# A change to a kernel

A Trainium2 kernel in raw Bass. Each change is traced through the code before it is run; then its result is given, and at the end why.

## The inputs

From the reference program:

~~~python
D_MODEL = 1024
BATCH = 1
SEQ = 128
DEPTH = 2
DEC_BATCH = 1
DEC_SEQ = 256
PAST_LEN = 128
GRID_W = 64
D_CONV = 512
CONV_K = 31
N_HEADS = 8
QK_NOPE = 64
QK_ROPE = 32
QK_DIM = QK_NOPE + QK_ROPE
V_DIM = 64
Q_LORA = 256
KV_LORA = 128
N_GROUPS = 4
EXPERTS_PER_GROUP = 4
N_EXPERTS = N_GROUPS * EXPERTS_PER_GROUP
TOP_K_IN_GROUP = 2
D_EXPERT = 256
ROPE_BASE = 10000.0
Q_BLOCK = 128
EPS = 1e-6
IN_W = 2 * D_CONV + Q_LORA + KV_LORA + QK_ROPE + 2 * D_MODEL
kernel_name = 'hybrid_conv_mla_hmoe_diffusion_step'
~~~

The reference program's inputs, by name, type and shape:

~~~text
x_prompt: float32 [1, 128, 1024]
x_sample: float32 [1, 256, 1024]
cache_ckv: float32 [1, 2, 128, 128]
cache_krope: float32 [1, 2, 128, 32]
c: float32 [1, 1024]
c_ctx: float32 [1024]
w_ada: float32 [2, 1024, 6144]
b_ada: float32 [2, 6144]
norm1: float32 [2, 1024]
w_in: float32 [2, 1024, 3488]
q_lora_norm: float32 [2, 256]
w_uq: float32 [2, 256, 768]
kv_lora_norm: float32 [2, 128]
w_ukv: float32 [2, 128, 1024]
q_norm: float32 [2, 96]
k_norm: float32 [2, 96]
w_o: float32 [2, 512, 1024]
conv_dw: float32 [2, 31, 512]
conv_dw_b: float32 [2, 512]
conv_ln_g: float32 [2, 512]
conv_ln_b: float32 [2, 512]
w_pw2: float32 [2, 512, 1024]
w_out: float32 [2, 1024, 1024]
norm2: float32 [2, 1024]
w_group: float32 [2, 1024, 4]
b_group: float32 [2, 4]
w_expert: float32 [2, 1024, 16]
b_expert: float32 [2, 16]
w1: float32 [2, 16, 1024, 256]
w3: float32 [2, 16, 1024, 256]
w2: float32 [2, 16, 256, 1024]
~~~

## The kernel

This version passes the check below. Parts that the changes do not touch are left out, as marked.

~~~python
from contextlib import ExitStack
import numpy as np
import concourse.bass as bass
from concourse import mybir
F32 = mybir.dt.float32
I32 = mybir.dt.int32
F32R = mybir.dt.float32r
ALU = mybir.AluOpType
ACT = mybir.ActivationFunctionType
AX_X = mybir.AxisListType.X
P = 128
LAYERS = 2
D = 1024
KD = D // P
CTX, LAT, PAST = 128, 256, 128
TOK = CTX + LAT
TT = TOK // P
# ... lines 18 to 24 left out
H, NOPE, ROPE, VD = 8, 64, 32, 64
QK = NOPE + ROPE
NF = ROPE // 4
QL, KVL = 256, 128
LAT_W = QL + KVL + ROPE
# ... lines 30 to 37 left out
Z_W = U_W - 2 * HALF
Z_LAT = CTX + HALF
UNIT = 2048
SLOTS = 6
ADA_UNITS = 6 * D * KD // UNIT
ADA_FIRST = 2 * D * KD // UNIT
# ... lines 44 to 46 left out
ADA_AHEAD = 3
ADA_BANK = 7
# ... lines 49 to 51 left out
def pre_stream(l):
    ada = iter([("ada", n) for n in range(ADA_FIRST, ADA_UNITS)])
# ... lines 54 to 79 left out
PRE = [[e for e in pre_stream(l) if l < LAYERS - 1 or e[0] != "next"] for l in range(LAYERS)]
PRE_AT = [{e: n for n, e in enumerate(units)} for units in PRE]
# ... lines 82 to 87 left out
SPLIT = [e for e in PRE[0] if e[0] in ("lat", "glu", "gate", "wo", "pw2", "wout")]
SPLIT_AT = {e: n for n, e in enumerate(SPLIT)}
PRE_SPLITS = len(SPLIT)
EARLY_SPLITS = SPLIT_AT[("wo", 0)]
MOE_PLACES = 4
def place_of(n):
    if SPLIT_AT[("gate", 0)] <= n < EARLY_SPLITS:
        return (n - SPLIT_AT[("gate", 0)]) % 2
    return (n - EARLY_SPLITS + 2) % 3 if n >= EARLY_SPLITS else n % 3
# ... lines 97 to 113 left out
C_ID, C_ONE, C_TRI, C_SLOT, C_FOLD, C_ROPE, C_ORD, C_ADA = 0, 128, 256, 384, 512, 544, 544 + 64, 544 + 68
# ... lines 115 to 121 left out
BACK_BANKS = (2, 3, 6, 7, 0, 1, 4, 5)
# ... lines 123 to 139 left out
def adas_after(l, kind, c):
    n = PRE_AT[l][(kind, c)] + 1
    out = []
    while n < PRE_UNITS[l] and PRE[l][n][0] in ("ada", "next"):
        out.append(PRE[l][n])
# ... lines 145 to 156 left out
TURN_BANKS = (3, 4, ADA_BANK)
# ... lines 158 to 171 left out
        if i in WO_AHEAD:
            out.append(("wo", WO_AHEAD[i]))
    return out
def pre_jobs():
    jobs = []
    def add(name, index, taker, bank=None):
        if bank is None:
            bank = add.next
            add.next = (add.next + 1) % add.banks
# ... lines 181 to 186 stand in the diff
        add("glu_a", c, "dve")
        add("glu_b", c, "act")
        if c == LATT_AFTER:
            for n in range(3):
                add("latT", n, "dve")
    for j in range(QUADS):
        add("cpart", j, "act")
# ... lines 194 to 208 left out
    for kind, n in attention_steps():
        if kind == "scores":
            add("s", n, "act", SCORE_BANKS[n % 3])
        elif kind == "turn":
            add("pT", n, "act" if n % 2 else "dve", TURN_BANKS[n % 3])
        elif kind == "weigh" and n % TT == TT - 1:
            add("oT", n // TT, "dve", 5 + n // TT % 2)
    add.next, add.banks = 0, ADA_BANK
# ... lines 217 to 226 left out
    add("ss", 1, "act", 3)
# ... lines 228 to 244 left out
def build(nc, wpre, wmoe, x0, cond, par_in, const_in, x_out, ckv_out, kr_out):
    ctx = ExitStack()
    with ctx:
        def sem(name):
            return ctx.enter_context(nc.semaphore(name))
# ... lines 250 to 276 left out
        amp = place("amp", 2 * KD * 2).rearrange("p (w c s) -> p w c s", w=2, c=KD)
        rs_at = region(Z_W)
        rs = place("rs", Z_W, at=rs_at)
# ... lines 280 to 287 left out
        eps = place("eps", 2)
        counts = place("counts", 2 * LAYERS + 1, I32)
        rounds, before = counts[0:1, 0:LAYERS], counts[0:1, LAYERS:2 * LAYERS + 1]
# ... lines 291 to 322 left out
        w_hi = [place(f"w_hi{n}", UNIT, F32R, at=places_at + 4 * 2 * UNIT * n) for n in range(2)]
        w_lo = [place(f"w_lo{n}", UNIT, F32R, at=places_at + 4 * (2 * n + 1) * UNIT) for n in range(2)]
# ... lines 325 to 371 left out
        lat_r = sm(6)
# ... lines 373 to 410 left out
        ps = ctx.enter_context(nc.psum_tensor("ps", [P, 8, 512], F32))
        ident = const[:, C_ID:C_ID + P]
        ones = const[:, C_ONE:C_ONE + P]
# ... lines 414 to 423 left out
        def slot(s, n=1):
            return ring[:, s * UNIT:(s + n) * UNIT]
# ... lines 426 to 439 left out
        split_hi = sem("split_hi")
        split_lo = sem("split_lo")
        split_used = sem("split_used")
# ... lines 443 to 455 left out
        sum_hi_done = sem("sum_hi_done")
        hrow_hi_done = sem("hrow_hi_done")
        hT_hi_done = sem("hT_hi_done")
        hg_hi_done = sem("hg_hi_done")
        y_hi_done = sem("y_hi_done")
        layer_set = sem("layer_set")
# ... lines 462 to 468 stand in the diff
        squared = sem("squared")
        sq_summed = sem("sq_summed")
        head_summed = sem("head_summed")
        head_rooted = sem("head_rooted")
        qk_ready = sem("qk_ready")
        conv_done = sem("conv_done")
# ... lines 475 to 502 left out
        x_moe = sem("x_moe")
# ... lines 504 to 506 left out
        def pre_slot(l, n):
            return (PRE_BASE[l] + n) % SLOTS
        def value_of(eng, e):
            return e if isinstance(e, int) else eng.snap(e)
        def moe_slot(l, m):
            return pre_slot(l, PRE_UNITS[l] + m)
# ... lines 513 to 526 left out
        def wait_full(eng, l, name, index=0):
            eng.wait_ge(psum_full, l * len(FULL_JOBS) + (FULL[(name, index)] + 1))
        def wait_taken(eng, l, name, index=0):
            who, n = TAKEN[(name, index)]
            eng.wait_ge(taken[who], l * N_TAKEN[who] + (n + 1))
# ... lines 532 to 537 left out
        def ps_of(name, index=0):
            return ps[:, JOBS[JOB[(name, index)]][2], :]
        def splits_before(eng, l, done):
            return value_of(eng, l * PRE_SPLITS + done * PAIR_UNITS)
        def wait_made(eng, base, n):
            eng.wait_ge(split_lo, base + (n + 2))
        def make_hi(eng, l, base, use16, n):
            at = PRE_AT[l][SPLIT[n]]
            eng.wait_ge(w_landed[pre_slot(l, at)], use16 + turns_in(l, at))
            earlier = [m for m in range(EARLY_SPLITS if n >= EARLY_SPLITS else 0, n) if place_of(m) == place_of(n)]
            if earlier:
                eng.wait_ge(split_used, base + (earlier[-1] + 1))
            nc.scalar.activation(w_hi[place_of(n)], slot(pre_slot(l, at)), ACT.Copy).then_inc(split_hi, 1)
        def make_lo(eng, l, base, n):
            eng.wait_ge(split_hi, base + (n + 1))
            nc.vector.tensor_tensor(w_lo[place_of(n)], slot(pre_slot(l, PRE_AT[l][SPLIT[n]])),
                                    w_hi[place_of(n)].bitcast(F32), ALU.subtract).then_inc(split_lo, 1)
        def lower(out, whole, leading):
            return nc.vector.tensor_tensor(out, whole, leading.bitcast(F32), ALU.subtract)
        block = ctx.enter_context(nc.Block())
        @block.sync
        def _(sp):
# ... lines 560 to 563 left out
            for l in range(LAYERS):
                done = rounds_before(sp, l)
                base = splits_before(sp, l, done)
                raw_base = PRE_BASE[l] - l * PRE_SPLITS
                def wait_read(n):
                    e = PRE[l][n]
                    if e in SPLIT_AT:
                        sp.wait_ge(split_lo, base + (SPLIT_AT[e] + 2))
                    else:
                        sp.wait_ge(raw_used, raw_base + sum(e not in SPLIT_AT for e in PRE[l][:n + 1]))
                for n in range(PRE_UNITS[l]):
                    if n >= SLOTS:
                        wait_read(n - SLOTS)
                    elif l > 0:
                        sp.wait_ge(split_lo, base + (n - SLOTS + 2))
                    sp.dma_start(slot(pre_slot(l, n)), wpre[PRE_BASE[l] + n]).then_inc(w_landed[pre_slot(l, n)], 16)
                def experts(i, pair, layers_first=False):
                    split_base = splits_before(sp, l, i)
                    for m in range(PAIR_UNITS):
# ... lines 583 to 585 left out
                        else:
                            sp.wait_ge(split_lo, split_base + (PRE_SPLITS + m - SLOTS + 2))
                        sp.dma_start(slot(at), wmoe[l, pair, m]).then_inc(w_landed[at], 16)
# ... lines 589 to 599 left out
            total = rounds_before(sp, LAYERS)
            for c in range(0, KD, 2):
                sp.wait_ge(x_moe, total * KD + (c + 2))
                sp.dma_start(x_out[:, c:c + 2, :], x[:, c:c + 2, :]).then_inc(x_stored, 16)
            sp.wait_ge(x_stored, 16 * KD // 2)
            sp.wait_ge(ckv_stored, 32 * LAYERS)
        @block.gpsimd
# ... lines 607 to 613 stand in the diff
                pool.wait_ge(loaded, 32)
                nc.gpsimd.tensor_tensor(conv_diag, fold.unsqueeze(1).broadcast_to([P, TAPS, QUAD]),
                                        dw[:, 0, :].unsqueeze(2).broadcast_to([P, TAPS, QUAD]), ALU.mult
                                        ).then_inc(taps_spread, 1)
                wait_taken(pool, l, "latT", 2)
                pool.dma_start(ckv_out[l], ckvT[:, 0:CTX]).then_inc(ckv_stored, 16)
                pool.dma_start(kr_out[l], kr[:, 0, :]).then_inc(ckv_stored, 16)
# ... lines 621 to 629 left out
        def _(pe):
            mm = nc.tensor.matmul
            held = []
            def first(ins):
                if held:
                    ins.then_inc(held.pop(0), 1)
                return ins
            def transposes(out, srcs):
                for n, src in enumerate(srcs):
                    m = nc.tensor.transpose(out[:, n * P:(n + 1) * P], src, ident)
                    if n == 0 and len(srcs) > 1:
                        first(m)
                return m
            def product(out, lhs, rhs):
                n = len(lhs)
                for i in range(n):
                    m = mm(out, lhs[i], rhs[i], start=(i == 0), stop=(i == n - 1))
                    if i == 0 and n > 1:
                        first(m)
                return m
            def split_product(out, lhs, rhs, start=True, stop=True, await_chunk=None):
                n = len(lhs)
                for i, ((lh, ll), (rh, rl)) in enumerate(zip(lhs, rhs)):
                    if await_chunk is not None:
                        await_chunk(i)
                    for j, (a, b) in enumerate(((lh, rh), (lh, rl), (ll, rh))):
                        m = mm(out, a, b, start=(start and i == 0 and j == 0), stop=(stop and i == n - 1 and j == 2))
                        if i == 0 and j == 0:
                            first(m)
                return m
            def ada_rows_of(w, u, units):
                w = v3(w, KD)
                at = COND_AT - 2 * u
                for c in range(2):
                    for j in range(4):
                        m = mm(ps[32 * j:32 * j + 32, ADA_BANK, 0:ADA_COLS], condp[:, 2 * j + c, at:at + 32], w[:, 2 * j + c, :],
# ... lines 666 to 669 left out
            def ada_columns(batches):
                pe.wait_ge(ada_taken, batches)
                for c in range(2):
                    m = mm(ps[:, ADA_BANK, c * 32:(c + 1) * 32], ada_rows[:, c * P:(c + 1) * P], fold, start=True, stop=True)
                    if c == 0:
                        first(m)
# ... lines 676 to 678 left out
            for l in range(LAYERS):
                done = rounds_before(pe, l)
                base = splits_before(pe, l, done)
                base16 = landed16(pe, done)
                def begin(name, index=0, source=None):
                    j = JOB[(name, index)]
                    bank = JOBS[j][2]
                    earlier = [(n, i) for n, i, b, _ in JOBS[:j] if b == bank][-1:] + ([source] if source else [])
                    last = {TAKEN[e][0]: e for e in sorted(earlier, key=lambda e: TAKEN[e][1])}
                    for e in last.values():
                        wait_taken(pe, l, *e)
                    return ps[:, bank, :]
                def raw_unit(kind, c):
                    at = PRE_AT[l][(kind, c)]
                    pe.wait_ge(w_landed[pre_slot(l, at)], base16 + turns_in(l, at))
                    return slot(pre_slot(l, at))
                def split_unit(kind, c, chunks, width=None):
                    n = SPLIT_AT[(kind, c)]
                    wait_made(pe, base, n)
                    used = chunks * width if width else UNIT
                    hi, lo = (v3(a[place_of(n)][:, 0:used], chunks) for a in (w_hi, w_lo))
                    return lambda a, b: [(hi[:, d, a:b], lo[:, d, a:b]) for d in range(chunks)]
                def pairs(hi, lo, chunks, a, b):
                    return [(hi[:, d, a:b], lo[:, d, a:b]) for d in range(chunks)]
                def first_rows(b, k):
                    if k == 0:
                        pe.wait_ge(adaT_taken, b)
                    m = ada_rows_of(raw_unit("first", k * FIRST_STEPS + b), k, 2)
# ... lines 707 to 709 left out
                def ada(entry):
                    kind, n = entry
                    first_unit, end = ADA_PARTS[kind]
                    w = raw_unit(kind, n)
                    if n == first_unit:
                        pe.wait_ge(adaT_taken, batches_before(l, kind))
                        if kind == "next":
                            wait_taken(pe, l, "pT", max(i for i in range(SCORES) if TURN_BANKS[i % 3] == ADA_BANK))
                        else:
                            pe.wait_ge(x_moe, done * KD + (BACK_BANKS.index(ADA_BANK) + 1))
                    m = ada_rows_of(w, n - first_unit, end - first_unit)
                    if n == end - 1:
                        m.then_inc(ada_full, 1)
# ... lines 723 to 743 stand in the diff
                    for b in range(1, FIRST_STEPS):
                        first_rows(b, 0)
                        first_rows(b, 1)
                        ada_columns(b + 1)
                        latent(2 * b - 2, outs)
                        latent(2 * b - 1, outs)
# ... lines 750 to 759 stand in the diff
                        if c == LAT_ADA:
                            for e in adas_after(l, "lat", 1):
                                ada(e)
                tokens = pairs(h_hi, h_lo, KD, 0, TOK)
                for c in range(KC):
                    w = split_unit("glu", c, KD)
                    for half, name in enumerate(("glu_a", "glu_b")):
                        out = begin(name, c)
                        split_product(out[:, 0:TOK], w(half * P, (half + 1) * P), tokens).then_inc(psum_full, 1)
                    held.append(split_used)
                    for e in adas_after(l, "glu", c):
                        ada(e)
                    if c == LATT_AFTER:
                        for n in range(3):
                            out = begin("latT", n, source=("lat", TT - 1))
                            transposes(out, [cq[:, t, n * P:(n + 1) * P] if n < 2 else ckv[:, t, :] for t in range(TT)]
                                       ).then_inc(psum_full, 1)
                outs = [begin("cpart", j, source=("glu_a", 0)) for j in range(QUADS)]
                pe.wait_ge(taps_spread, l + 1)
                settle(pe)
                for tap in range(TAPS):
                    for j in range(QUADS):
                        rows, cols = slice(QUAD * j, QUAD * (j + 1)), slice(QUAD * (tap % QUADS), QUAD * (tap % QUADS + 1))
                        m = mm(outs[j][cols, 0:Z_W], conv_diag[rows, tap, :], u[rows, 0, tap:tap + Z_W],
                               start=(tap < QUADS), stop=(tap >= TAPS - QUADS))
                        if tap == TAPS - 1:
                            m.then_inc(psum_full, 1)
                w = raw_unit("uq", 0)
                for j in range(2 * TT):
                    t, half = divmod(j, 2)
                    out = begin("q", j, source=("latT", 1))
                    n = H * QK // 2
                    product(out[:, 0:n], [cqT[:, c, t * P:(t + 1) * P] for c in range(2)],
                            [w[:, c * H * QK + half * n:c * H * QK + (half + 1) * n] for c in range(2)]
                            ).then_inc(psum_full, 1)
                held.append(raw_used)
                w = raw_unit("ukv", 0)
                for t in range(KT):
                    for half, name in enumerate(("k", "v")):
                        out = begin(name, t, source=("latT", 2))
                        product(out[:, 0:512], [ckvT[:, t * P:(t + 1) * P]], [w[:, half * 512:(half + 1) * 512]]
                                ).then_inc(psum_full, 1)
                held.append(raw_used)
                out = begin("csum")
                wait_taken(pe, l, "cpart", QUADS - 1)
                for j in range(QUADS):
                    m = mm(out[QUAD * j:QUAD * (j + 1), 0:Z_W], fold, conv_parts[:, j, :], start=True, stop=True)
                m.then_inc(psum_full, 1)
                for c in range(KD):
                    w = split_unit("gate", c, KD)
                    for half in range(2):
                        out = begin("gate", 2 * c + half)
                        split_product(out[:, 0:TOK], w(half * P, (half + 1) * P), tokens).then_inc(psum_full, 1)
# ... lines 813 to 818 left out
                product(out[:, 0:Z_W], [ones] * KC, [z[:, c, :] for c in range(KC)]).then_inc(psum_full, 1)
                for n, (name, tiles) in enumerate((("qT", TT), ("kT", KT))):
                    pe.wait_ge(qk_ready, l * 2 + (n + 1))
                    for hd in range(H):
                        out = begin(name, hd)
                        transposes(out[0:QK, :], [q[:, t, hd, :] if n == 0 else k[:, t, hd, :] for t in range(tiles)]
                                   ).then_inc(psum_full, 1)
                    if n == 0:
                        out = begin("var")
                        pe.wait_ge(z_squared, l + 1)
                        product(out[:, 0:Z_W], [ones] * KC, [u[:, c, HALF:HALF + Z_W] for c in range(KC)]
                                ).then_inc(psum_full, 1)
                        ada_columns(batches_before(l, "ada") + 1)
                def scores(i):
# ... lines 833 to 836 left out
                    product(out[:, 0:n], [qT[0:QK, hd, t * P:(t + 1) * P]], [keys]).then_inc(psum_full, 1)
                def turn_probs(i):
                    hd, t = score_of(i)
                    out = begin("pT", i)
                    if TURN_BANKS[i % 3] == ADA_BANK and i < 3:
                        pe.wait_ge(adaT_taken, batches_before(l, "ada") + 1)
# ... lines 843 to 845 left out
                    m.then_inc(psum_full, 1)
                def weigh(n):
# ... lines 848 to 857 left out
                    m.then_inc(psum_full if t == TT - 1 else pv_done, 1)
                def wo_ahead(c):
                    n = SPLIT_AT[("wo", 0)]
                    hi, lo = (v3(a[place_of(n)], 4) for a in (w_hi, w_lo))
                    a, b = c * P, (c + 1) * P
                    if c == 0:
                        wait_made(pe, base, n)
# ... lines 865 to 870 left out
                hi, lo = (v3(a[place_of(n)], 4)[:, 3, :] for a in (w_hi, w_lo))
                wait_taken(pe, l, "oT", 3)
                for c in range(4):
                    a, b = c * P, (c + 1) * P
                    split_product(ps_of("wo", c)[:, 0:TOK], [(hi[:, a:b], lo[:, a:b])], pairs(oT_hi, oT_lo, 4, 0, TOK)[3:],
                                  start=False).then_inc(psum_full, 1)
# ... lines 877 to 879 left out
                def widen(name, n, rhs, await_first=None):
                    w = split_unit(name, n, len(rhs))
                    for c in range(4):
# ... lines 883 to 885 left out
                        split_product(out[:, 0:TOK], w(c * P, (c + 1) * P), rhs).then_inc(psum_full, 1)
# ... lines 887 to 892 left out
                transposes(out, [shift_flat[:, b * P:(b + 1) * P].bitcast(F32) for b in range(2)]).then_inc(psum_full, 1)
# ... lines 894 to 896 left out
                def turn_rows(c):
                    out = begin("hrow", c)
                    pe.wait_ge(xa_ready, l * KD + (c + 1))
                    transposes(out, [xa[:, c, t * P:(t + 1) * P] for t in range(TT)]).then_inc(psum_full, 1)
# ... lines 901 to 920 left out
                for c in range(KD):
# ... lines 922 to 925 left out
                    split_product(out[:, 0:TOK], w(half * P, (half + 1) * P), tokens,
                                  await_chunk=(lambda i: pe.wait_ge(merged, l * KD + (i + 1))) if c == 0 else None
                                  ).then_inc(psum_full, 1)
# ... lines 929 to 933 left out
                logit_tile(6, 0, True).then_inc(psum_full, 1)
# ... lines 935 to 938 left out
                pe.wait_ge(sq_ready, l * 2 * KD + 2 * KD)
                for t in range(TT):
                    m = mm(out[:, t:t + 1], h[:, KD - 1, t * P:(t + 1) * P], ones[:, 0:1], start=False, stop=(t == TT - 1))
                m.then_inc(psum_full, 1)
# ... lines 943 to 954 left out
                m.then_inc(psum_full, 1)
# ... lines 956 to 964 left out
                m.then_inc(psum_full, 1)
# ... lines 966 to 970 left out
                if l < LAYERS - 1:
                    pe.wait_ge(adaT_taken, batches_before(l, "next") + 1)
# ... lines 973 to 1003 left out
                def pair_round(i, leads, last):
# ... lines 1005 to 1007 left out
                    def up(e, half):
# ... lines 1009 to 1013 left out
                        if half == 0:
                            if e < 2:
                                pe.wait_ge(x_moe, i * KD + (BACK_BANKS.index(2 + e) + 1))
                            else:
                                pe.wait_ge(hm_ready, ex0 + (e - 1))
                        hi, lo = v3(w_hi[m % MOE_PLACES], 4), v3(w_lo[m % MOE_PLACES], 4)
# ... lines 1020 to 1034 left out
                    def down(e):
# ... lines 1036 to 1040 left out
                        hi, lo = v3(w_hi[m % MOE_PLACES], 2), v3(w_lo[m % MOE_PLACES], 2)
# ... lines 1042 to 1087 left out
                    for c in range(BACK_EARLY, KD):
                        bank = BACK_BANKS[c]
# ... lines 1090 to 1108 left out
        def _(act):
            af = nc.scalar.activation
            count = [0]
            def chain(ins):
                count[0] += 1
                ins.then_inc(act_order, 1)
                act.wait_ge(act_order, count[0])
# ... lines 1116 to 1120 left out
            af(cond_sb[:, :, :], cond_sb[:, :, :], ACT.Silu).then_inc(cond_ready, 1)
            act.wait_ge(set_up, 1)
            for l in range(LAYERS):
                done = rounds_before(act, l)
                base = splits_before(act, l, done)
                base16 = landed16(act, done)
                act.wait_ge(x_loaded, 16)
# ... lines 1128 to 1140 stand in the diff
                        if l > 0 and c == 0 or l == 0 and c % 2 == 0:
                            act.wait_ge(layer_set, c // 2 + 1 if l == 0 else FIRST_STEPS + l)
                        act.wait_ge(xn_ready, l * KD + (c + 1))
                        for st, (a, b) in enumerate(((0, CTX), (CTX, TOK))):
                            m = af(h_hi[:, c, a:b], h[:, c, a:b], ACT.Identity, bias=mod[:, c, st:st + 1], scale=1.0)
                        m.then_inc(h_hi_done, 1)
                        if l == 0 and c == 3:
                            hi(1)
                norm()
                hi(2)
                for t in range(TT):
                    wait_full(act, l, "lat", t)
                    src = ps_of("lat", t)
                    for n, (a, b) in enumerate(((0, QL), (QL, QL + KVL), (QL + KVL, QL + KVL + ROPE))):
                        dst = lat_ss[:, n * 3 + t:n * 3 + t + 1] if n < 2 else kr_ss[:, t:t + 1]
                        af(unused[:, t * LAT_W + a:t * LAT_W + b], src[:, a:b], ACT.Square, accum_out=dst)
                chain(af(unused[:, TT * LAT_W:TT * LAT_W + ROPE], pf("cache_kr"), ACT.Square, accum_out=kr_ss[:, TT:TT + 1]))
                af(lat_r[:, 0:3], lat_ss[:, 0:3], ACT.Sqrt, bias=eps[:, 0:1], scale=1.0 / QL)
                af(lat_r[:, 3:6], lat_ss[:, 3:6], ACT.Sqrt, bias=eps[:, 0:1], scale=1.0 / KVL).then_inc(lat_rms, 1)
                hi(3)
                hi(4)
                for c in range(KC):
# ... lines 1163 to 1165 left out
                    af(sig[:, c % 2, :], ps_of("glu_b", c)[:, 0:TOK], ACT.Sigmoid).then_inc(taken["act"], 1)
                    if c < KC - 1:
                        hi(5 + c)
                for j in range(QUADS):
                    wait_full(act, l, "cpart", j)
                    af(conv_parts[:, j, :], ps_of("cpart", j)[:, 0:Z_W], ACT.Copy).then_inc(taken["act"], 1)
                n_sq = 0
                for j in range(2 * TT):
# ... lines 1174 to 1177 left out
                    elif n_sq == 0:
                        wait_taken(act, l, "glu_a", KC - 1)
                    src = ps_of("q", j)[:, 0:H * QK // 2]
                    af(scratch[:, n_sq % 2, 0:H * QK // 2], src, ACT.Square).then_inc(squared, 1)
                    af(q[:, t, half * 4:half * 4 + 4, :], src.rearrange("p (h d) -> p h d", h=4), ACT.Copy
                       ).then_inc(taken["act"], 1)
                    n_sq += 1
                for t in range(KT):
                    wait_full(act, l, "k", t)
                    act.wait_ge(sq_summed, l * 10 + (n_sq - 1))
                    src = ps_of("k", t)
                    af(scratch[:, n_sq % 2, :], src, ACT.Square).then_inc(squared, 1)
                    af(k[:, t, :, 0:NOPE], src.rearrange("p (h d) -> p h d", h=H), ACT.Copy).then_inc(taken["act"], 1)
                    n_sq += 1
                    wait_full(act, l, "v", t)
                    af(v[:, t, :], ps_of("v", t), ACT.Copy).then_inc(taken["act"], 1)
                wait_full(act, l, "csum")
                af(z[:, 0, :], ps_of("csum")[:, 0:Z_W], ACT.Identity, bias=pf("dw_b")[:, 0:1]).then_inc(taken["act"], 1)
                act.wait_ge(head_summed, l + 1)
                af(head_r[:, 0:24], head_ss[:, 0:24], ACT.Sqrt, bias=eps[:, 1:2], scale=1.0)
                af(head_r[:, 24:56], head_ss[:, 24:56], ACT.Sqrt, bias=eps[:, 0:1], scale=1.0 / QK).then_inc(head_rooted, 1)
                for c in range(2 * KD):
                    wait_full(act, l, "gate", c)
                    af(gates[:, c, :], ps_of("gate", c)[:, 0:TOK], ACT.Sigmoid).then_inc(taken["act"], 1)
                    if c % 2 and 8 + c // 2 < EARLY_SPLITS:
                        hi(8 + c // 2)
                for hd in range(H):
                    wait_full(act, l, "qT", hd)
                    af(qT[0:QK, hd, :], ps_of("qT", hd)[0:QK, 0:TOK], ACT.Copy).then_inc(taken["act"], 1)
# ... lines 1207 to 1210 left out
                af(rs[:, :], ps_of("var")[:, 0:Z_W], ACT.Sqrt, bias=eps[:, 0:1], scale=1.0 / DC).then_inc(taken["act"], 1)
                for hd in range(H):
                    wait_full(act, l, "kT", hd)
                    af(kT[0:QK, hd, :], ps_of("kT", hd)[0:QK, :], ACT.Copy).then_inc(taken["act"], 1)
                def soft(i):
# ... lines 1216 to 1220 left out
                    af(probs[i % PROBS][:, 0:n], ps_of("s", i)[:, 0:n], ACT.Exp, bias=row_max[:, i:i + 1],
                       accum_out=row_sum[:, i:i + 1]).then_inc(taken["act"], 1)
                def copy_pT(i):
# ... lines 1224 to 1227 left out
                    af(probsT[:, i % TURNED, 0:n], ps_of("pT", i)[:, 0:n], ACT.Copy).then_inc(taken["act"], 1)
                def oT_top(p):
                    wait_full(act, l, "oT", p)
                    af(oT_hi[:, p, :], ps_of("oT", p)[:, 0:TOK], ACT.Copy).then_inc(oT_hi_done, 1)
# ... lines 1232 to 1255 left out
                af(srow, v3(ps_of("srow")[:, 0:2 * P], 2), ACT.Copy).then_inc(taken["act"], 1)
# ... lines 1257 to 1263 left out
                def rows_top(c):
                    wait_full(act, l, "hrow", c)
                    af(hrow_hi[:, :, c * P:(c + 1) * P], v3(ps_of("hrow", c)[:, 0:TOK], TT), ACT.Copy).then_inc(hrow_hi_done, 1)
                for c in range(KD):
# ... lines 1268 to 1272 left out
                    af(h[:, c, :], x[:, c, :], ACT.Square).then_inc(sq_ready, 1)
# ... lines 1274 to 1276 left out
                af(lrow, ps_of("lrow")[:, 0:XW], ACT.Copy).then_inc(taken["act"], 1)
                wait_full(act, l, "ss", 1)
                af(rms, ps_of("ss", 1)[:, 0:TT], ACT.Sqrt, bias=eps[:, 0:1], scale=1.0 / D).then_inc(taken["act"], 1)
# ... lines 1280 to 1292 left out
                def make_hi_of(i):
                    mbase = act.snap(splits_before(act, l, i) + PRE_SPLITS)
                    m16 = act.snap(landed16(act, i))
                    def hi(m):
                        act.wait_ge(w_landed[moe_slot(l, m)], m16 + turns_in(l, PRE_UNITS[l] + m))
                        act.wait_ge(split_used, mbase + (m - MOE_PLACES + 1))
                        af(w_hi[m % MOE_PLACES], slot(moe_slot(l, m)), ACT.Copy).then_inc(split_hi, 1)
                    return hi
                def pair_round(i, last):
                    hi = make_hi_of(i)
# ... lines 1303 to 1331 left out
                with act.Fori(0, n) as p:
                    i0 = act.snap(done + p * PAIRS)
                    hi = make_hi_of(i0)
# ... lines 1335 to 1338 left out
                    hi(1)
# ... lines 1340 to 1343 left out
                    hi(2)
# ... lines 1345 to 1347 left out
        def _(dve):
            vt = nc.vector.tensor_tensor
            vs = nc.vector.tensor_scalar
            stt = nc.vector.scalar_tensor_tensor
# ... lines 1352 to 1357 left out
            def chain(ins):
                mark(ins)
                dve.wait_ge(dve_order, count[0])
# ... lines 1361 to 1364 left out
            mark(nc.vector.memset(eps[:, 0:1], EPS))
            mark(nc.vector.memset(eps[:, 1:2], EPS * QK))
            chain(nc.vector.memset(condp[:, :, :], 0.0))
# ... lines 1368 to 1371 left out
            mark(vs(oh_r[:, TT, :], const[:, 0:GROUPS], 0.0, None, ALU.mult))
            rewind()
            def ada_copy(batches):
                dve.wait_ge(ada_full, batches)
                copy(ada_rows, ps[:, ADA_BANK, 0:ADA_COLS]).then_inc(ada_taken, 1)
            def ada_finish(batches, out, bias, units):
                dve.wait_ge(adaT_full, batches)
                src = ps[:, ADA_BANK, 0:64].rearrange("p (c u s) -> p c u s", c=2, s=2)[:, :, 0:units, :]
                vt(out.rearrange("p (u c) s -> p c u s", c=2), src,
                   bias.rearrange("p (u c) -> p c u", c=2).unsqueeze(3).broadcast_to([P, 2, units, 2]), ALU.add
                   ).then_inc(adaT_taken, 1)
            def first_finish(b):
                dve.wait_ge(adaT_full, b + 1)
                src = ps[:, ADA_BANK, 0:64].rearrange("p (c u s) -> p c u s", c=2, s=2)[:, :, 0:2, :]
                out = mod[:, 0:2 * ADA_FIRST, :].rearrange("p (k b c) s -> p b c k s", k=2, c=2)[:, b]
                bias = const[:, C_ADA:C_ADA + 2 * ADA_FIRST].rearrange("p (k b c) -> p b c k", k=2, c=2)[:, b]
                vt(out, src, bias.unsqueeze(3).broadcast_to([P, 2, 2, 2]), ALU.add).then_inc(adaT_taken, 1)
            dve.sem_inc(split_lo, 1)
            dve.sem_inc(x_moe, KD)
# ... lines 1391 to 1407 stand in the diff
                               pf(name)[:, a:b].unsqueeze(2).broadcast_to([P, b - a, 2]), ALU.add, ALU.mult)
                def first_gain(b):
                    ada_copy(b + 1)
                    first_finish(b)
# ... lines 1412 to 1434 stand in the diff
                            if c < 4:
                                lo(c // 2)
                            below(c - 1)
                            below(c)
# ... lines 1439 to 1455 stand in the diff
                chain(nc.vector.reciprocal(lat_r, lat_r))
                for t in range(TT):
                    src = ps_of("lat", t)
                    vs(cq[:, t, :], src[:, 0:QL], lat_r[:, t:t + 1], None, ALU.mult)
                    vs(ckv[:, t, :], src[:, QL:QL + KVL], lat_r[:, 3 + t:4 + t], None, ALU.mult)
                    copy(kr[:, t, :], src[:, QL + KVL:QL + KVL + ROPE]).then_inc(taken["dve"], 1)
                mark(copy(kr[:, TT, :], pf("cache_kr")))
                lo(3)
                lo(4)
                taps_done = [TAPS] + [0] * (KC - 1)
                last_tap = [0] * KC
                def conv_taps(chunks, n):
                    for _ in range(n):
# ... lines 1469 to 1473 left out
                        if tap == 0:
                            wait_taken(dve, l, "glu_a", c)
                            m = vs(z[:, c, :], src, dw[:, c, 0:1], pf("dw_b")[:, c:c + 1], ALU.mult, ALU.add)
                        else:
                            dve.wait_ge(dve_order, last_tap[c])
                            m = stt(z[:, c, :], src, dw[:, c, tap:tap + 1], z[:, c, :], ALU.mult, ALU.add)
# ... lines 1480 to 1485 left out
                for c in range(KC):
                    wait_full(dve, l, "glu_a", c)
                    wait_taken(dve, l, "glu_b", c)
                    src = ps_of("glu_a", c)
                    vt(u[:, c, U_CTX:U_CTX + CTX], src[:, 0:CTX], sig[:, c % 2, 0:CTX], ALU.mult)
                    vt(u[:, c, U_LAT:U_LAT + LAT], src[:, CTX:TOK], sig[:, c % 2, CTX:TOK], ALU.mult
                       ).then_inc(taken["dve"], 1)
                    if c == LATT_AFTER:
                        mark(copy(ckvT[:, TOK:KEYS], pf("cache_ckv")))
                        for n in range(3):
# ... lines 1496 to 1498 left out
                            vs(dst, ps_of("latT", n)[:, 0:TOK], part, None, ALU.mult).then_inc(taken["dve"], 1)
                    if c:
                        conv_taps(c + 1, CONV_GLU[c])
                    if c < KC - 1:
                        lo(5 + c)
# ... lines 1504 to 1571 left out
                m.then_inc(taken["dve"], 1)
# ... lines 1573 to 1580 left out
                dve.wait_ge(adaT_taken, batches_before(l, "ada") + 1)
# ... lines 1582 to 1587 left out
                def copy_pT(i):
# ... lines 1589 to 1592 left out
                    copy(probsT[:, i % TURNED, 0:n], ps_of("pT", i)[:, 0:n]).then_inc(taken["dve"], 1)
                def invert(i):
                    wait_taken(dve, l, "s", i)
                    nc.vector.reciprocal(row_sum[:, i:i + 1], row_sum[:, i:i + 1]).then_inc(sums_inverted, 1)
                def oT_rest(p):
                    dve.wait_ge(oT_hi_done, l * 4 + (p + 1))
                    lower(oT_lo[:, p, :], ps_of("oT", p)[:, 0:TOK], oT_hi[:, p, :]).then_inc(taken["dve"], 1)
                def lo_half(half):
                    n = EARLY_SPLITS
                    a, b = half * (UNIT // 2), (half + 1) * (UNIT // 2)
                    dve.wait_ge(split_hi, base + (n + 1))
                    m = lower(w_lo[place_of(n)][:, a:b], slot(pre_slot(l, PRE_AT[l][SPLIT[n]]))[:, a:b], w_hi[place_of(n)][:, a:b])
                    if half == 1:
                        m.then_inc(split_lo, 1)
# ... lines 1607 to 1620 left out
                lo(EARLY_SPLITS + 1)
                lo(EARLY_SPLITS + 2)
                for c in range(KC):
                    dve.wait_ge(cT_hi_done, l * KC + (c + 1))
                    lower(cT_lo[:, c, 0:CTX], z[:, c, 0:CTX], cT_hi[:, c, 0:CTX])
                    m = lower(cT_lo[:, c, CTX:TOK], z[:, c, Z_LAT:Z_W], cT_hi[:, c, CTX:TOK])
                m.then_inc(conv_act, 1)
                shift2 = mod[:, 3 * KD:4 * KD, :]
                chain(vs(shift_flat, const[:, 0:KD * SHIFT_ROWS], 0.0, None, ALU.mult))
                by_quarter = shift2.rearrange("p (j b) s -> p j b s", b=2)
                chain(copy(shift_parts[:, :, :, 0:6:3], by_quarter))
                mark(copy(shift_parts[:, :, :, 1:6:3], by_quarter))
                lower(shift_parts[:, :, :, 2:6:3], by_quarter, shift_parts[:, :, :, 0:6:3]).then_inc(shift_split, 1)
                splits = iter(range(EARLY_SPLITS + 3, PRE_SPLITS))
                for c in range(KD):
                    wait_full(dve, l, "wo", c)
                    vt(gates[:, KD + c, :], gates[:, KD + c, :], ps_of("wo", c)[:, 0:TOK], ALU.mult
                       ).then_inc(taken["dve"], 1)
                    if c % 4 == 3:
                        lo(next(splits))
                def finish_sum(c):
                    dve.wait_ge(sum_hi_done, l * KD + (c + 1))
                    lower(h_lo[:, c, :], gates[:, c, :], h_hi[:, c, :]).then_inc(merged, 1)
                for c in range(KD):
                    wait_full(dve, l, "pw2", c)
                    vt(gates[:, c, :], gates[:, c, :], ps_of("pw2", c)[:, 0:TOK], ALU.mult).then_inc(taken["dve"], 1)
# ... lines 1647 to 1650 left out
                    if c % 4 == 3:
                        if c == KD - 1:
                            finish_sum(c)
                        lo(next(splits))
                def rows_rest(c):
                    dve.wait_ge(hrow_hi_done, l * KD + (c + 1))
                    lower(hrow_lo[:, :, c * P:(c + 1) * P], v3(ps_of("hrow", c)[:, 0:TOK], TT),
                          hrow_hi[:, :, c * P:(c + 1) * P]).then_inc(taken["dve"], 1)
                dve.wait_ge(gain2_ready, l + 1)
                mark(copy(xa[:, :, TOK:XW], shift2))
                for c in range(KD):
                    if l < LAYERS - 1 and c == KD - 2:
                        ada_copy(batches_before(l, "next") + 1)
                    if l < LAYERS - 1 and c == KD - 1:
                        ada_finish(batches_before(l, "next") + 1, mod[:, 0:2 * ADA_FIRST, :],
                                   pf("b_ada")[:, 2 * (ADA_UNITS - ADA_FIRST):2 * ADA_UNITS], ADA_FIRST)
# ... lines 1667 to 1673 stand in the diff
                                ALU.mult, ALU.add)
                    m.then_inc(taken["dve"], 1)
                    wait_taken(dve, l, "wout", c)
                    for st, (a, b) in enumerate(((0, CTX), (CTX, TOK))):
                        m = vs(xa[:, c, a:b], x[:, c, a:b], amp[:, 1, c, st:st + 1], None, ALU.mult)
                    m.then_inc(xa_ready, 1)
                    if c % 2:
                        for n in splits:
                            lo(n)
                            break
                mark(copy(prev[0:1, :], before[0:1, l:l + 1]))
                wait_taken(dve, l, "ss", 1)
                mark(nc.vector.reciprocal(inv, rms))
                mark(nc.vector.reciprocal(cwr[:, :, EPG], rms))
                mark(vs(rms_flat, const[:, 0:TT * P], 0.0, None, ALU.mult))
# ... lines 1689 to 1694 left out
                mark(lower(top[:, 0, :, 1], rms[:, 0:1].broadcast_to([P, QUADS]), top[:, 0, :, 0]))
                mark(lower(top[:, 1:TT, :, 4], rms[:, 1:TT].unsqueeze(2).broadcast_to([P, TT - 1, QUADS]), top[:, 1:TT, :, 3]))
                def b4(a):
                    return a.unsqueeze(2).broadcast_to([P, TT, 4])
                def one_hot(dst, src, m):
                    chain(vt(tie, src, b4(m), ALU.is_ge))
                    chain(stt(tie, tie, -8.0, order4.unsqueeze(1).broadcast_to([P, TT, 4]), ALU.mult, ALU.add))
                    chain(nc.vector.tensor_reduce(low, tie, AX_X, ALU.min))
                    return vt(dst, tie, b4(low), ALU.is_equal)
                wait_full(dve, l, "lg")
                src = ps_of("lg")[:, 0:(TT + 2) * NR].rearrange("p (t n) -> p t n", n=NR)
                chain(vt(lshift, src[:, TT:TT + 2, :], pf("route_b").unsqueeze(1).broadcast_to([P, 2, NR]), ALU.add))
                for t in range(TT):
                    m = stt(lg[:, t, :], src[:, t, :], inv[:, t:t + 1], lshift[:, min(t, 1), :], ALU.mult, ALU.add)
                m.then_inc(taken["dve"], 1)
                wait_taken(dve, l, "lg")
                g_lg = lg[:, :, 0:GROUPS]
                chain(nc.vector.tensor_reduce(best, g_lg, AX_X, ALU.max))
# ... lines 1713 to 1717 left out
                rank = ps_of("rank")[:, 0:(TT + 1) * 4].rearrange("p (t n) -> p t n", n=4)
                mark(vt(tie, rank[:, 0:TT, :], oh_g, ALU.mult))
                nc.vector.tensor_reduce(most[:, 0:1], rank[:, TT, :], AX_X, ALU.max).then_inc(taken["dve"], 1)
# ... lines 1721 to 1723 left out
                chain(vs(most[:, 1:2], most[:, 0:1], float(P), 1.0, ALU.is_gt, ALU.add))
                chain(stt(most[:, 2:3], most[:, 0:1], float(2 * P), most[:, 1:2], ALU.is_gt, ALU.add))
# ... lines 1726 to 1770 left out
                def make_lo_of(i):
                    mbase = dve.snap(splits_before(dve, l, i) + PRE_SPLITS)
                    def lo(m):
                        dve.wait_ge(split_hi, mbase + (m + 1))
                        lower(w_lo[m % MOE_PLACES], slot(moe_slot(l, m)), w_hi[m % MOE_PLACES]).then_inc(split_lo, 1)
                    return lo
                def pair_round(i, pair, last):
                    lo = make_lo_of(i)
# ... lines 1779 to 1796 left out
                    def total(n):
# ... lines 1798 to 1800 left out
                        lower(y_lo[b][:, lo512:hi512], ps[:, half, :], y_hi[b][:, lo512:hi512]).then_inc(y_dve, 1)
# ... lines 1802 to 1815 left out
                with dve.Fori(0, n) as p:
                    i0 = dve.snap(done + p * PAIRS)
                    make_pick(0)
                    lo = make_lo_of(i0)
# ... lines 1820 to 1910 left out
~~~

## The check

Each version is built for the chip and then run in the instruction-level simulator with its race detector on. The run must end, and the outputs must be finite and agree with the reference within bounds. A version can fail by a data race, a semaphore race, a deadlock, NaN or inf, wrong values, a read of memory that it has not written, or a refusal by the build. The simulator fills memory that was never written with NaN and refuses most reads of bytes that still belong to an earlier tile.

## Change 1, to the kernel above

~~~diff
--- before.py
+++ after.py
@@ -181,6 +181,7 @@
         jobs.append((name, index, bank, taker))
     add.next, add.banks = 0, ADA_BANK
     add("ss", 0, "act")
+    add("spread", 0, "dve", 0)
     for t in range(TT):
         add("lat", t, "dve", 4 + t)
     for c in range(KC):
@@ -462,7 +463,8 @@
         psum_full = sem("psum_full")
         taken = {"act": sem("psum_taken_by_act"), "dve": sem("psum_taken_by_dve")}
         sq_ready = sem("sq_ready")
-        squares_added = sem("squares_added")
+        root_spread = sem("root_spread")
+        lat_begun = sem("lat_begun")
         xn_ready = sem("xn_ready")
         h_ready = sem("h_ready")
         lat_rms = sem("lat_rms")
@@ -607,7 +609,7 @@
         def _(pool):
             pool.dma_start(par, par_in[0]).then_inc(par_loaded, 16)
             for l in range(LAYERS):
-                pool.wait_ge(squares_added, l + 1)
+                pool.wait_ge(sq_ready, l * 2 * KD + KD)
                 settle(pool)
                 nc.gpsimd.memset(u[:, :, :], 0.0).then_inc(u_cleared, 1)
                 pool.wait_ge(par_loaded, l * 16 + 16)
@@ -723,21 +725,38 @@
                     held.append(raw_used)
                 def square_sum():
                     out = begin("ss", 0)
-                    pe.wait_ge(squares_added, l + 1)
+                    for c in range(KD):
+                        pe.wait_ge(sq_ready, l * 2 * KD + (c + 1))
+                        for t in range(TT):
+                            m = mm(out[:, t:t + 1], h[:, c, t * P:(t + 1) * P], ones[:, 0:1],
+                                   start=(c + t == 0), stop=(c == KD - 1 and t == TT - 1))
+                            if c + t == 0:
+                                first(m)
+                    m.then_inc(psum_full, 1)
+                def spread_root():
+                    out = begin("spread")
+                    pe.wait_ge(root_spread, l + 1)
                     mm(out[:, 0:TOK], ones, rs[:, 0:TOK], start=True, stop=True).then_inc(psum_full, 1)
                 def latent(c, outs):
-                    w = split_unit("lat", c // 4, 4, LAT_W)(0, LAT_W)
+                    if l > 0 and c < 2:
+                        pe.wait_ge(lat_begun, l)
+                    else:
+                        wait_made(pe, base, SPLIT_AT[("lat", c // 4)])
+                    n = place_of(SPLIT_AT[("lat", c // 4)])
+                    a = c % 4 * LAT_W
+                    w = [(w_hi[n][:, a:a + LAT_W], w_lo[n][:, a:a + LAT_W])]
                     pe.wait_ge(h_ready, l * KD + (c + 1))
                     for t in range(TT):
                         m = split_product(outs[t][:, 0:LAT_W], pairs(h_hi, h_lo, KD, t * P, (t + 1) * P)[c:c + 1],
-                                          w[c % 4:c % 4 + 1], start=(c == 0), stop=(c == KD - 1))
+                                          w, start=(c == 0), stop=(c == KD - 1))
                         if c == KD - 1:
                             m.then_inc(psum_full, 1)
                     if c % 4 == 3:
                         held.append(split_used)
                 if l == 0:
+                    square_sum()
                     first_rows(0, 0)
-                    square_sum()
+                    spread_root()
                     first_rows(0, 1)
                     ada_columns(1)
                     outs = [begin("lat", t) for t in range(TT)]
@@ -750,10 +769,11 @@
                     latent(KD - 2, outs)
                     latent(KD - 1, outs)
                 else:
-                    for e in PRE[l][:ADA_AHEAD - 1]:
+                    square_sum()
+                    ada(PRE[l][0])
+                    spread_root()
+                    for e in PRE[l][1:ADA_AHEAD]:
                         ada(e)
-                    square_sum()
-                    ada(PRE[l][ADA_AHEAD - 1])
                     outs = [begin("lat", t) for t in range(TT)]
                     for c in range(KD):
                         latent(c, outs)
@@ -1128,13 +1148,15 @@
                 def hi(n):
                     make_hi(act, l, base, base16, n)
                 def norm():
+                    af(lat_r[:, 0:1], eps[:, 0:1], ACT.Sqrt)
+                    if l > 0:
+                        act.wait_ge(split_used, base)
+                        hi(0)
                     for c in range(KD):
                         act.wait_ge(x_moe, done * KD + (c + 1))
                         af(h[:, c, :], x[:, c, :], ACT.Square).then_inc(sq_ready, 1)
-                    if l > 0:
-                        hi(0)
                     wait_full(act, l, "ss", 0)
-                    af(rs[:, 0:TOK], ps_of("ss", 0)[:, 0:TOK], ACT.Sqrt, bias=eps[:, 0:1],
+                    af(lat_r[:, 0:TT], ps_of("ss", 0)[:, 0:TT], ACT.Sqrt, bias=eps[:, 0:1],
                        scale=1.0 / D).then_inc(taken["act"], 1)
                     hi(1 if l > 0 else 0)
                     for c in range(KD):
@@ -1391,17 +1413,13 @@
             for l in range(LAYERS):
                 done = rounds_before(dve, l)
                 base = splits_before(dve, l, done)
-                def add_squares(which, c):
-                    dve.wait_ge(sq_ready, l * 2 * KD + (which * KD + c + 1))
+                def add_squares(c):
+                    dve.wait_ge(sq_ready, l * 2 * KD + (KD + c + 1))
                     m = vt(rs[:, 0:TOK], h[:, 0, :] if c == 1 else rs[:, 0:TOK], h[:, c, :], ALU.add)
-                    if which == 1 and c == KD - 2:
+                    if c == KD - 2:
                         m.then_inc(sums_ready, 1)
-                    elif c < KD - 1:
+                    else:
                         chain(m)
-                    else:
-                        m.then_inc(squares_added, 1)
-                for c in range(1, KD):
-                    add_squares(0, c)
                 dve.wait_ge(par_loaded, l * 16 + 16)
                 def gain(which, name, a=0, b=KD):
                     return stt(amp[:, which, a:b, :], mod[:, 24 * which + 8 + a:24 * which + 8 + b, :], 1.0,
@@ -1412,23 +1430,38 @@
                     dve.wait_ge(adaT_taken, b + 1)
                     gain(0, "norm1", 2 * b, 2 * b + 2).then_inc(layer_set, 1)
                     dve.wait_ge(layer_set, b + 1)
+                def lo(n):
+                    make_lo(dve, l, base, n)
+                def lat_part(a, b):
+                    dve.wait_ge(split_hi, base + 1)
+                    return lower(w_lo[place_of(0)][:, a:b], slot(pre_slot(l, PRE_AT[l][SPLIT[0]]))[:, a:b],
+                                 w_hi[place_of(0)][:, a:b])
+                def root():
+                    wait_taken(dve, l, "ss", 0)
+                    chain(nc.vector.reciprocal(lat_r[:, 0:TT], lat_r[:, 0:TT]))
+                    for t in range(TT):
+                        m = vs(rs[:, t * P:(t + 1) * P], ident, lat_r[:, t:t + 1], None, ALU.mult)
+                    m.then_inc(root_spread, 1)
                 if l == 0:
+                    root()
                     first_gain(0)
                 else:
                     dve.wait_ge(adaT_taken, batches_before(l, "ada"))
                     gain(0, "norm1").then_inc(layer_set, 1)
-                def lo(n):
-                    make_lo(dve, l, base, n)
+                    root()
+                    lat_part(0, 2 * LAT_W).then_inc(lat_begun, 1)
                 def norm(below):
-                    wait_taken(dve, l, "ss", 0)
-                    chain(nc.vector.reciprocal(rs[:, 0:TOK], rs[:, 0:TOK]))
+                    wait_full(dve, l, "spread")
                     for c in range(KD):
                         for st, (a, b) in enumerate(((0, CTX), (CTX, TOK))):
-                            m = stt(h[:, c, a:b], x[:, c, a:b], amp[:, 0, c, st:st + 1], rs[:, a:b], ALU.mult, ALU.mult)
+                            m = stt(h[:, c, a:b], x[:, c, a:b], amp[:, 0, c, st:st + 1], ps_of("spread")[:, a:b],
+                                    ALU.mult, ALU.mult)
                         m.then_inc(xn_ready, 1)
                         if l > 0:
-                            if c > 1:
-                                below(c - 2)
+                            if c > 0:
+                                below(c - 1)
+                            if c == 1:
+                                lat_part(2 * LAT_W, 4 * LAT_W).then_inc(split_lo, 1)
                             if c == 2:
                                 lo(1)
                         elif c % 2:
@@ -1439,17 +1472,17 @@
                             if c < KD - 1:
                                 first_gain(c // 2 + 1)
                 if l > 0:
-                    lo(0)
                     dve.wait_ge(layer_set, FIRST_STEPS + l)
                 def below(c):
                     dve.wait_ge(h_hi_done, l * KD + (c + 1))
                     for st, (a, b) in enumerate(((0, CTX), (CTX, TOK))):
                         m = stt(h_lo[:, c, a:b], h[:, c, a:b], mod[:, c, st:st + 1],
                                 h_hi[:, c, a:b].bitcast(F32), ALU.add, ALU.subtract)
+                        if c == KD - 1 and st == 0:
+                            m.then_inc(taken["dve"], 1)
                     m.then_inc(h_ready, 1)
                 norm(below)
                 if l > 0:
-                    below(KD - 2)
                     below(KD - 1)
                 lo(2)
                 dve.wait_ge(lat_rms, l + 1)
@@ -1667,7 +1700,7 @@
                     if 3 <= c < HROW_EARLY + 3:
                         rows_rest(c - 3)
                     if c > 1:
-                        add_squares(1, c - 1)
+                        add_squares(c - 1)
                     wait_full(dve, l, "wout", c)
                     for st, (a, b) in enumerate(((0, CTX), (CTX, TOK))):
                         m = stt(x[:, c, a:b], ps_of("wout", c)[:, a:b], mod[:, 16 + c, st:st + 1], x[:, c, a:b],
~~~

### Trace

**Step 1. Diff in order.**
- Jobs: adds `("spread", 0)`, bank 0, taker dve, between `ss 0` and `lat`.
- Semaphores: drops `squares_added`, adds `root_spread` and `lat_begun`.
- Pool: the `u` memset now waits for `sq_ready` at l*16+8.
- PE: `square_sum` makes 24 one-column matmuls from `h` into bank 0. `spread_root` multiplies `ones` by `rs` into bank 0. `latent` slices `w_hi`/`w_lo` and waits for `lat_begun` when l > 0 and c < 2. `square_sum` now comes first in both branches.
- ACT: a dummy Sqrt into `lat_r[:, 0:1]`. For l > 0, a wait for `split_used` at base and `hi(0)` precede the squares. The root goes to `lat_r[:, 0:3]`.
- DVE: the first seven-add sum goes. `root` builds diagonals in `rs`; `lat_part` splits unit 0 in two parts. `norm` reads `spread` from PSUM, and `below(7)` increments `taken["dve"]`.

**Step 2. Values.** `out[:, t:t+1]` receives `h[:, c, tile t].T @ ones[:, 0:1]`, which is each token's sum on its own partition. Only c+t == 0 has `start`. The Trainium skill's PSUM page says that start clears the bits of the whole bank on the written quadrants, so columns 1 and 2 overwrite at c=0 and add afterwards. `rs[:, t*P:(t+1)*P]` is `ident` scaled per partition by the reciprocal root, and `ones.T @ rs` copies entry j to every partition at column t*128+j. The mathematics is right. fp32 operands and a 384-column output fit one bank.

**Step 3. Job order.** PE increments `psum_full` for ss, spread and lat in job order. `begin("spread")` finds `ss 0` as the last bank 0 job and waits for ACT's taken. `add.next` stays at 1, since the bank is explicit. The glu sequence runs 1, 2, 3, 4, 5, 6, 0, so `glu_a 3` waits for DVE's spread increment. That increment is on `below(7)` at st 0, after the wait for `h_hi_done` 8, which follows `xn_ready` 8 and thus the last spread read. `h_ready` is on st 1, so there is one increment per instruction. This precedes the three lat increments, in agreement with the job order.

**Step 4. Can layer 0 block?** ACT squares all eight chunks without PE, thanks to `dve.sem_inc(x_moe, KD)`. PE sums, ACT takes the root, and DVE's `root()` precedes `first_gain(0)`. PE runs `first_rows(0, 0)`, then waits for `root_spread` 1, which does not need the ada result. Then `ada_columns(1)` releases `first_gain(0)`. No cycle appears.

**Step 5. Unit 0 in layer 1.** `lat_part(0, 832)` waits for `split_hi` base+1, made by `hi(0)`, and signals `lat_begun` 1. `latent(0)` and `latent(1)` read columns 0 to 831 only. At c == 1 in norm, columns 832 to 1663 are made and `split_lo` is incremented; `latent(2)` and `latent(3)` use `wait_made(..., 0)`, that is base+2, which includes the initial increment of one. `lo(1)` comes afterwards at c == 2. All 4*416 = 1664 columns are covered. The order of `split_lo` holds.

**Step 6. Does `act.wait_ge(split_used, base)` lock with PE?** PE delays some increments through `held`, popping them at the next `first(m)`. If the last MoE unit's increment were still held, ACT would wait for it before squaring while PE waited for `sq_ready` 17. The lines that end a round are left out. The back products come after the down units and could pop it, but this stays unsettled and no deadlock can be claimed.

**Step 7. Removed waits on bank 0 at the layer boundary.** The old `square_sum` waited for `squares_added`, l+1. That required all eight squares, each behind `act.wait_ge(x_moe, done * KD + (c + 1))`, so all eight MoE chunk additions had finished before PE touched bank 0.
The new loop starts with `pe.wait_ge(sq_ready, l * 2 * KD + (c + 1))`. For l=1, c=0 this is 17, which one square provides. That square needed `x_moe` at done*8+1, chunk 0 alone.
`BACK_BANKS = (2, 3, 6, 7, 0, 1, 4, 5)` places the previous layer's final chunk 4 in bank 0. Its addition to x is known finished only at `x_moe` done*8+5. Two printed lines confirm this meaning of the count: `up` waits `BACK_BANKS.index(2 + e) + 1` before reusing bank 2 or 3, and `ada` waits `BACK_BANKS.index(ADA_BANK) + 1` for bank 7.

**Step 8. Does another line close that gap?** `begin("ss", 0)` looks only in `JOBS[:j]`, which is empty for j=0, and has no source, so it emits no wait. Queue order on PE places its own chunk 4 write before the new matmul, but does not order the addition's read. ACT's `split_used` wait concerns PE's use of weights, not PSUM reads. The `ada` wait for done*8+4 now follows `square_sum`, and index 4 would need 5 anyway. The first matmul with `start=True` may overwrite column 0 of bank 0 while chunk 4 is being read or still awaits reading. Waiting for square 5 happens only at c=4, after twelve writes into bank 0. The end of PE's round is left out, but no printed wait supplies this order.

**Step 9. Lat banks 4 to 6 at layer 1.** Their first write waits for `h_ready`, which follows the complete spread, hence all eight squares and all x chunks. Those banks are closed.

**Step 10. Other reuse.** The norm overwrites `h` only after `spread` full, which follows all square matmuls on PE. ACT's later `rs` write for `var` follows the spread product through the layer's chain. The dummy Sqrt reads `eps` behind `set_up`, and PE consumes nothing from `lat_r`. Pool's `sq_ready` threshold covers all eight x chunks. `add_squares(1..6)` retains indices l*16+10 through l*16+15. DVE reads one PSUM tensor in norm's `stt`, the other tensor being in SBUF.

**Step 11. Weighing.** The arithmetic and new handoffs hold. The lost order is specific: at layer 1, PE's first square sum enters bank 0 after one x chunk, while that bank's old reader finishes with chunk 5 of eight. A race detector should report this as unordered PE write against the earlier PSUM read. Wrong values would only be a later consequence; a held increment blocking ACT is possible but unsupported. The forecast is a data race, with the omitted round ending as the main uncertainty.

Verdict before the run: it fails with a data race (chance of passing: 17 in 100).

### Result

The version failed with a data race.

~~~text
PsumBankConflict: PSUM bank conflict (core 0): PE WRITE(ps) and the earlier DVE READ(ps) both use PSUM bank 0, partitions 0-31, and nothing orders them: the earlier instruction is DVE instruction #604 and engine PE is only synchronized with DVE instructions through #596.
Prior Instruction I-10903 : DVE TensorScalarPtr out=[dt.float32@x_50_set+1664:[[3072, 128], [1, 256]]] in=[dt.float32@ps_set+128:[[4096, 128], [1, 256]], dt.float32@mod_57_set+89:[[96, 128], [1, 1]], dt.float32@x_50_set+1664:[[3072, 128], [1, 256]]] op0=AluOpType.mult reverse0=False op1=AluOpType.add reverse1=False apply_transpose=False is_tensor_scalar_addr=False is_scalar_tensor_tensor=True is_tensor_tensor_scan=False negate_second_output=False  update:S[x_moe]++1
Current Instruction I-4514 :  PE Matmult wait:S[sq_ready]>=17 out=[dt.float32@ps_set:[[4096, 128], [1, 1]]] in=[dt.float32@const_52_set+128:[[628, 128], [1, 1]], dt.float32@gates_73_set:[[6144, 128], [1, 128]]] start_tensor_calc=True stop_tensor_calc=False tile_size=(128, 128) tile_position=(0, 0) 
~~~

## Trying a fix

Steps 7 and 8 found it: PE's `sq_ready` >= 17 covers DVE only through #596, chunk 0, while #604 at x offset 1664 = 4*384+128 is chunk 4's reader of bank 0. The first write must wait for five squares, `BACK_BANKS.index(0) + 1`.

~~~diff
--- before.py
+++ after.py
@@ -727,5 +727,5 @@
                     out = begin("ss", 0)
                     for c in range(KD):
-                        pe.wait_ge(sq_ready, l * 2 * KD + (c + 1))
+                        pe.wait_ge(sq_ready, l * 2 * KD + max(c + 1, BACK_BANKS.index(0) + 1))
                         for t in range(TT):
                             m = mm(out[:, t:t + 1], h[:, c, t * P:(t + 1) * P], ones[:, 0:1],
~~~

At layer 1 the first wait becomes 21. The fifth square follows `x_moe` at done*8+5, so chunk 4's read of bank 0 precedes PE's first write. ACT makes these squares without needing this sum, so no cycle is added, and layer 0 only waits for five squares instead of one. Banks 4 to 7 keep their own waits. The remaining risk is a later layer 1 fault that this one hid. Chance of passing: 87 in 100.

The patched version passed the check.

The run confirms that with the first wait raised no conflict is left in the simulator; the patched version was not run on a chip. It cures the fault and keeps the change, giving up the overlap of the first four chunks' sum matmuls with the squares up to the fifth, in layer 0 too, where no earlier read calls for it. "must wait for five squares": by the same count, a wait on PE for `x_moe` at `done * KD + 5` before the first matmul would serve too; it was not run.

## Why change 1 failed

The rule, from the Trainium skill's PSUM page: accesses of two engines to one bank and quadrant must be ordered, whatever the columns. Before the change the wait for `squares_added` gave that order, since it needed all eight squares and so all eight chunk additions. By that page, if they overlap on a chip, the hardware raises a PSUM_COLLISION error and the reader mostly gets wrong data. Not run on a chip.

The trace in hindsight. The forecast was right. Steps 7 and 8 decided it and hold. Step 3's "The glu sequence runs 1, 2, 3, 4, 5, 6, 0" rests on left-out lines: `latT` jobs are added when c == `LATT_AFTER`, whose value is not printed, so `glu_a 3` in bank 0 is a guess. Step 6 rested on the left-out round end. The patched version keeps `act.wait_ge(split_used, base)` and ends, which settles that doubt for the simulator.

To carry over. When a wait for a whole sum is replaced by waits per chunk, list which earlier reads and writes of the PSUM bank by other engines the old wait covered, and compare each one's place in its loop with the count that the first new wait reaches.
